# A change to a kernel

A Trainium2 kernel in Tile. Each change is traced through the code before it is run; then its result is given, and at the end why.

## The inputs

From the reference program:

~~~python
D_MODEL = 1024
BATCH = 1
SEQ = 1024
DEPTH = 1
CHUNK = 64
N_MEM = 256
MEM_HEADS = 4
MEM_HEAD_DIM = D_MODEL // MEM_HEADS
MIX_WIDTH = D_MODEL
HG_WIDTH = MIX_WIDTH // 2
HG_HEADS = 4
HG_HEAD_DIM = HG_WIDTH // HG_HEADS
SB_WIDTH = MIX_WIDTH - HG_WIDTH
SB_HEADS = 8
SB_HEAD_DIM = SB_WIDTH // SB_HEADS
SB_BLOCK = 128
D_FF = 2816
IN_COLS = 4 * HG_WIDTH + 3 * SB_WIDTH
EPS = 1e-6
kernel_name = "hybrid_hgrn2_stickbreaking_macaron_layer"
_drawn_inputs = setup_inputs
def setup_inputs(seed: int = 0) -> dict:
    key = jax.random.key(seed)
    ks = jax.random.split(key, 24)
    f32 = jnp.float32
    def w(k, shape, fan_in, gain=1.0):
        return (jax.random.normal(k, shape, f32) * (gain * fan_in ** -0.5)).astype(f32)
    def norm_gain(k, shape):
        return (1.0 + 0.02 * jax.random.normal(k, shape, f32)).astype(f32)
    return {
        "x": jax.random.normal(ks[0], (BATCH, SEQ, D_MODEL), f32),
        "mem": jax.random.normal(ks[1], (BATCH, N_MEM, D_MODEL), f32),
        "ffn1_norm": norm_gain(ks[2], (DEPTH, D_MODEL)),
        "ffn1_w_gu": w(ks[3], (DEPTH, D_MODEL, 2 * D_FF), D_MODEL),
        "ffn1_w_down": w(ks[4], (DEPTH, D_FF, D_MODEL), D_FF),
        "mix_norm": norm_gain(ks[5], (DEPTH, D_MODEL)),
        "w_in": w(ks[6], (DEPTH, D_MODEL, IN_COLS), D_MODEL),
        "hg_lb_raw": (0.5 * jax.random.normal(ks[7], (DEPTH + 1, HG_WIDTH), f32)).astype(f32),
        "hg_gnorm": norm_gain(ks[8], (DEPTH, HG_WIDTH)),
        "sb_gnorm": norm_gain(ks[9], (DEPTH, SB_WIDTH)),
        "w_out": w(ks[10], (DEPTH, MIX_WIDTH, D_MODEL), MIX_WIDTH),
        "mem_q_norm": norm_gain(ks[11], (DEPTH, D_MODEL)),
        "mem_kv_norm": norm_gain(ks[12], (DEPTH, D_MODEL)),
        "mem_w_q": w(ks[13], (DEPTH, D_MODEL, D_MODEL), D_MODEL),
        "mem_w_kv": w(ks[14], (DEPTH, D_MODEL, 2 * D_MODEL), D_MODEL),
        "mem_w_o": w(ks[15], (DEPTH, D_MODEL, D_MODEL), D_MODEL),
        "ffn2_norm": norm_gain(ks[16], (DEPTH, D_MODEL)),
        "ffn2_w_gu": w(ks[17], (DEPTH, D_MODEL, 2 * D_FF), D_MODEL),
        "ffn2_w_down": w(ks[18], (DEPTH, D_FF, D_MODEL), D_FF),
        "final_norm": norm_gain(ks[19], (D_MODEL,)),
    }
def setup_inputs(seed=0):
    import zlib
    import numpy as np
    out = dict(_drawn_inputs(seed))
    spreads = {}
    factors = {'ffn1_norm': 5.357,
     'mix_norm': 2.816,
     'hg_gnorm': 8.0,
     'sb_gnorm': 14.311,
     'mem_q_norm': 8.0,
     'mem_kv_norm': 8.0,
     'ffn2_norm': 8.0,
     'final_norm': 8.052}
    for name, (base, spread) in spreads.items():
        noise = np.random.default_rng([zlib.crc32(name.encode()), seed]).standard_normal(out[name].shape)
        drawn = base * np.exp(spread * noise) if base else spread * noise
        out[name] = __import__('jax').numpy.asarray(drawn.astype(out[name].dtype))
    for name, factor in factors.items():
        out[name] = (out[name] * factor).astype(out[name].dtype)
    return out
~~~

## The kernel

This version passes the check below. Parts that the changes do not touch are left out, as marked.

~~~python
# ... lines 1 to 4 stand in the diff
from concourse._compat import with_exitstack
F32 = mybir.dt.float32
F32R = mybir.dt.float32r
I32 = mybir.dt.int32
U32 = mybir.dt.uint32
AF = mybir.ActivationFunctionType
ALU = mybir.AluOpType
AX = mybir.AxisListType
PSUM = bass.MemoryType.PSUM
DRAM = bass.MemoryType.DRAM
P = 128
T = 1024
D = 1024
DC = D // P
H = 512
FF = 2816
FC = FF // P
NM = 256
# ... lines 23 to 25 left out
def hybrid_layer(ctx, tc, x, mem, ffn1_norm, ffn1_w_gu, ffn1_w_down, mix_norm, w_in, hg_lb_raw,
# ... lines 27 to 29 left out
    x, mem, out = x[0], mem[0], out[0]
    ffn1_w_gu, ffn1_w_down, ffn2_w_gu, ffn2_w_down = ffn1_w_gu[0], ffn1_w_down[0], ffn2_w_gu[0], ffn2_w_down[0]
    w_in, w_out, mem_w_q, mem_w_kv, mem_w_o = w_in[0], w_out[0], mem_w_q[0], mem_w_kv[0], mem_w_o[0]
    def pool(stack, name, bufs=1, space=None, side=None):
        kw = {} if space is None else {"space": space}
        if side:
            kw["side"] = side
        return stack.enter_context(tc.tile_pool(name=name, bufs=bufs, reuse_waits="tile", **kw))
    const = pool(ctx, "const")
    small = pool(ctx, "small")
    wraw = pool(ctx, "wraw", 2)
    xp = pool(ctx, "xp")
    hp = pool(ctx, "hp")
    dram = pool(ctx, "spill", 1, DRAM)
    ident = const.tile([P, P], F32, name="ident")
    nc.gpsimd.memset(ident, 0.0)
    nc.gpsimd.affine_select(out=ident, in_=ident, compare_op=ALU.not_equal, fill=1.0, base=0,
                            pattern=[[-1, P]], channel_multiplier=1)
    GF1, GMIX, GMQ, GMKV, GF2, GFIN, GHG, GSB, GLB = 0, 8, 16, 24, 32, 40, 48, 52, 56
    NG = 64
# ... lines 50 to 79 stand in the diff
        nc.tensor.matmul(ps, lh, rl, start=False, stop=False)
        nc.tensor.matmul(ps, ll, rh, start=False, stop=stop)
    def proj_steps(ps, unit, h, order=range(DC)):
        wh, wl = unit
        for n, k in enumerate(order):
            mm3(ps, (wh[:, k, :], wl[:, k, :]), h[k], n == 0, n == DC - 1)
            yield
    def proj(ps, unit, h, order=range(DC)):
        for _ in proj_steps(ps, unit, h, order):
            pass
    def interleave(main, steps, fill, units):
        done = 0
        for i, _ in enumerate(main):
            while done < (i + 1) * units // steps:
                done += 1
                next(fill, None)
        for _ in fill:
            pass
    def rsqrt(ss, n, scale, keep=""):
        ms = small.tile([P, n], F32, name=f"ms{n}")
        y = small.tile([P, n], F32, name=f"y{n}{keep}", bufs=1 if keep else 3)
        u = small.tile([P, n], F32, name=f"u{n}")
        b = small.tile([P, n], I32, name=f"b{n}")
        nc.vector.tensor_scalar(ms, ss, scale, EPS, op0=ALU.mult, op1=ALU.add)
        nc.vector.tensor_scalar(b, ms.bitcast(I32), 1, None, op0=ALU.logical_shift_right)
        nc.vector.tensor_scalar(y.bitcast(I32), b, -1.0, RSQRT_SEED, op0=ALU.mult, op1=ALU.add)
        for _ in range(3):
            nc.vector.tensor_tensor(u, y, y, op=ALU.mult)
            nc.vector.scalar_tensor_tensor(u, u, -0.5, ms, op0=ALU.mult, op1=ALU.mult)
            nc.vector.scalar_tensor_tensor(y, u, 1.5, y, op0=ALU.add, op1=ALU.mult)
        return y
    xT = {}
    def arrive(c, hf, g0, sqp, acc, lift=True):
        sq = sqp.tile([P, H], F32, name=f"sqa{hf}") if hf not in acc else sqp.tile([P, H], F32, name="sq", bufs=2)
        nc.scalar.activation(sq, xT[c, hf], AF.Square)
        if hf in acc:
            nc.gpsimd.tensor_tensor(acc[hf], acc[hf], sq, op=ALU.add)
        else:
            acc[hf] = sq
        if lift:
            lift_chunk(c, hf, g0)
    def lift_chunk(c, hf, g0):
        g = G[:, g0 + c:g0 + c + 1]
        hi = hp.tile([P, H], F32R, name=f"hh{c}_{hf}")
        lo = hp.tile([P, H], F32R, name=f"hl{c}_{hf}")
        nc.scalar.activation(hi, xT[c, hf], AF.Copy, scale=g)
        nc.vector.scalar_tensor_tensor(lo, xT[c, hf], g, hi.bitcast(F32), op0=ALU.mult, op1=ALU.subtract)
        hT[hf][c] = (hi, lo)
    def inv_rms(hf, acc, psn, tag):
        ps = psn.tile([P, H], F32, name=tag)
        for t in range(4):
            nc.tensor.matmul(ps[:, t:t + 1], acc[hf][:, t * P:(t + 1) * P], ones, start=True, stop=True)
        return rsqrt(ps[:, 0:4], 4, 1.0 / D, f"h{hf}")
    def spread(y, psn, tag, rp, name):
        ps = psn.tile([P, H], F32, name=tag)
        for t in range(4):
            nc.tensor.matmul(ps[:, t * P:(t + 1) * P], y[:, t:t + 1].broadcast_to([P, P]), ident,
                             start=True, stop=True)
        rs = rp.tile([P, H], F32, name=name)
        nc.scalar.activation(rs, ps, AF.Copy)
        return rs
# ... lines 141 to 193 stand in the diff
        nc.gpsimd.memset(halves, 0.0)
        nc.gpsimd.memset(halves[0:64, 0:1], 1.0)
        nc.gpsimd.memset(halves[64:128, 1:2], 1.0)
        swap = const.tile([P, P], F32R, name="swap")
        nc.scalar.activation(swap[:, 0:64], ident[:, 64:128], AF.Copy)
        nc.scalar.activation(swap[:, 64:128], ident[:, 0:64], AF.Copy)
        masks = {}
        for m in (1, 2, 4, 8, 16, 32, 64):
            mk = const.tile([P, P // 2], F32, name=f"mask{m}")
            nc.gpsimd.memset(mk, 1.0)
            nb = P // (2 * m)
            nc.gpsimd.affine_select(out=mk, in_=mk, compare_op=ALU.is_ge, fill=0.0, base=0,
                                    pattern=[[-2 * m, nb], [0, m]], channel_multiplier=1)
# ... lines 207 to 222 stand in the diff
            for n, (a, w) in enumerate(zip(group, rows)):
                wsl = (w[0][:, d * P:(d + 1) * P], w[1][:, d * P:(d + 1) * P])
                mm3(ps, wsl, a, n == 0, n == len(group) - 1)
                yield
            nc.vector.scalar_tensor_tensor(xT[d, hf], ps, scale, xT[d, hf], op0=ALU.mult, op1=ALU.add)
            if done:
                done(d, hf)
# ... lines 230 to 236 stand in the diff
            sc = pool(st, "fsc", 2)
            sqp = pool(st, "fsq", 1)
            psd = pool(st, "psd", 3, PSUM)
            psn = pool(st, "psnf", 1, PSUM, "right")
# ... lines 241 to 261 stand in the diff
                    proj(ps, up, hT[hf])
                    nc.vector.tensor_tensor(act[hf], act[hf], ps, op=ALU.mult)
                    a.append(split(ap, f"a{hf}", act[hf], [P, H]))
                group.append((a, down))
                if len(group) == 2:
                    last = c == FC - 1
                    for hf in range(2):
                        add_rows(psd, [g[0][hf] for g in group], [g[1] for g in group], hf, 0.5,
                                 (lambda d, hf: done(d, hf, sqp, acc)) if last else None)
                        if last:
                            tail(hf, acc, psn, psg, ap)
                    group = []
    ys, rs = [None, None], [None, None]
    def to_mixers(hf, acc, psn, psg, ap):
        for c in range(DC):
            xs[c, hf] = dram.tile([P, H], F32, name=f"xs{c}_{hf}")
            nc.sync.dma_start(out=xs[c, hf], in_=xT[c, hf])
# ... lines 279 to 285 stand in the diff
        n = 2 if pair else 1
        ps = psp.tile([P, H], F32, name=tag)
        for t in range(4):
            nc.tensor.matmul(ps[:, n * t:n * (t + 1)], sq[:, t * P:(t + 1) * P], halves if pair else ones,
                             start=True, stop=True)
        y = rsqrt(ps[:, 0:4 * n], 4 * n, 1.0 / dim)
        yield
        yield
        bc = psp.tile([P, H], F32, name=tag)
        for t in range(4):
            for e in range(n):
                w = P // n
                nc.tensor.matmul(bc[e * w:(e + 1) * w, t * P:(t + 1) * P],
                                 y[:, n * t + e:n * t + e + 1].broadcast_to([P, w]), ident, start=True, stop=True)
        yield
        return bc
    def sb_proj(p, r):
        for n, c0 in (("q", 2048 + P * p), ("k", 2560 + P * p)):
            unit = load_cols(mw, w_in, [c0])
            for hf in range(2):
# ... lines 306 to 312 stand in the diff
            for q in range(2):
                t0 = (2 * jj + q) % 4 * P
                hh = hT[jj // 2]
                for k in range(DC):
                    wh, wl = units[k // 4]
                    lhs = (hh[k][0][:, t0:t0 + P], hh[k][1][:, t0:t0 + P])
# ... lines 319 to 325 stand in the diff
                vh = v[:, q, :].rearrange("p (a b) -> p a b", b=64)[:, 0::3, :]
                vl = v[:, q, :].rearrange("p (a b) -> p a b", b=64)[:, 1:3, :]
                src = ps[:, q, 0:P].rearrange("p (e r) -> p e r", e=2)
                nc.scalar.activation(vh, src, AF.Copy, scale=y)
                nc.vector.scalar_tensor_tensor(vl, src, y, vh.bitcast(F32), op0=ALU.mult, op1=ALU.subtract)
                nc.scalar.activation(iv[:, q, :], ps[:, q, P:2 * P], AF.Copy, scale=y)
            r["v", jj] = v
            r["i", jj] = iv
    SB_PROJ_UNITS = 64
    nb_ = [0]
    def b_tile():
        nb_[0] += 1
        n = nb_[0] % 6
        if n < 4:
            return sbp.tile([P, H], F32, name="b", bufs=4)
        return xp.tile([P, H], F32, name=("x7_0", "x7_1")[n - 4])
    def sb_attend(p, r):
# ... lines 343 to 346 left out
        def z_steps(hf, e, g):
            rows = slice(64 * e, 64 * e + 64)
            for t in (2 * g, 2 * g + 1):
                width = (t + 1) * P
# ... lines 351 to 353 left out
                for s0 in ((0,) if width <= H else (H, 0)):
# ... lines 355 to 369 left out
                    nc.vector.tensor_tensor_scan(rev, rev, rev, 1.0 if carry is None else carry,
                                                 op0=ALU.mult, op1=ALU.bypass)
                    nc.vector.tensor_tensor(b[:, 0:n - 1], b[:, 0:n - 1], om[:, 1:n], op=ALU.mult)
                    if carry is not None:
                        nc.vector.tensor_tensor(b[:, n - 1:n], b[:, n - 1:n], carry, op=ALU.mult)
# ... lines 375 to 377 left out
        def turn(hf, e, g, jj):
            diag = jj == g
            tr = pst.tile([P, H], F32, name="tr")
            offs = {2 * jj: 2 * P if diag else 0, 2 * jj + 1: 0 if diag else 2 * P}
            for j in (2 * jj, 2 * jj + 1):
                for t in (2 * g, 2 * g + 1):
                    if j > t:
                        continue
# ... lines 386 to 393 stand in the diff
            nc.scalar.activation(wh[:, lo:H], tr[:, lo:H], AF.Copy)
            nc.vector.tensor_tensor(wl[:, lo:H], tr[:, lo:H], wh[:, lo:H].bitcast(F32), op=ALU.subtract)
            return wh, wl, offs
        def values(hf, e, g, jj, turned):
            wh, wl, offs = turned
            for j in (2 * jj, 2 * jj + 1):
                ws = slice(offs[j], offs[j] + 2 * P)
                vv = r["v", jj][:, j % 2, e * P:(e + 1) * P]
                oo = halfway[hf, e][:, g % 2 * 2 * P:(g % 2 + 1) * 2 * P]
                nc.tensor.matmul(oo, vv, wh[:, ws], start=j == 0 and g % 2 == 0, stop=False, skip_group_check=True)
                nc.tensor.matmul(oo, vv, wl[:, ws], start=False, stop=False, skip_group_check=True)
        def finish_head(hf, e):
# ... lines 406 to 412 stand in the diff
            if e == 0:
                halfway["sq", hf] = msc.tile([P, H], F32, name="sq")
                halfway["ob", hf] = msc.tile([P, H], F32, name="ob")
            sq, ob = halfway["sq", hf], halfway["ob", hf]
            nc.scalar.activation(sq[rows, :], o[rows, :], AF.Square)
            nc.scalar.activation(ob[rows, :], o[rows, :], AF.Copy, scale=G[rows, GSB + p:GSB + p + 1])
            yield
            if e == 1:
                bc = yield from head_rms(pst, "tr", sq, True, 64)
                mixed[4 + p, hf] = xp.tile([P, H], F32, name=f"x{4 + p}_{hf}")
                nc.vector.tensor_tensor(mixed[4 + p, hf], ob, bc, op=ALU.mult)
        yield from z_steps(*groups[0])
        for i, (hf, e, g) in enumerate(groups):
# ... lines 426 to 429 left out
            for jj in range(g + 2):
                if jj <= g:
                    turned[jj] = turn(hf, e, g, jj)
# ... lines 433 to 447 left out
            if g % 2:
                later.append(finish_head(hf, e))
        for l in later:
            yield from l
    SB_STEPS = 80
    def hg_proj(n, r):
        uq, uf, ug = [load_cols(mw, w_in, [c0 + P * n]) for c0 in (0, 512, 1536)]
        for hf in range(2):
            ps = psa.tile([P, H], F32, name="acc")
            yield from proj_steps(ps, uq, hT[hf])
            r["hq", hf] = hgp.tile([P, H], F32, name="hq", bufs=2)
            nc.vector.tensor_tensor(r["hq", hf], ps, rs[hf], op=ALU.mult)
        for hf in range(2):
            ps = psa.tile([P, H], F32, name="acc")
            yield from proj_steps(ps, uf, hT[hf])
            f = hgp.tile([P, H], F32, name="hf", bufs=2)
            k = hgp.tile([P, H], F32, name="hk", bufs=2)
            nc.vector.tensor_tensor(f, ps, rs[hf], op=ALU.mult)
            nc.scalar.activation(f, f, AF.Sigmoid)
            nc.vector.tensor_scalar(f, f, oml[:, n:n + 1], lb[:, n:n + 1], op0=ALU.mult, op1=ALU.add)
            nc.vector.tensor_scalar(k, f, -1.0, 1.0, op0=ALU.mult, op1=ALU.add)
# ... lines 469 to 475 stand in the diff
            nc.scalar.activation(sg, gs, AF.Sigmoid)
            nc.vector.scalar_tensor_tensor(gs, sg, G[:, GHG + n:GHG + n + 1], gs, op0=ALU.mult, op1=ALU.mult)
            r["hg", hf] = gs
    HG_PROJ_UNITS = 48
    def hg_attend(n, r):
        sl = [slice(j * P, (j + 1) * P) for j in range(4)]
# ... lines 482 to 488 left out
        def pair_scores(hf, m):
# ... lines 490 to 495 left out
            dst = A[hf].rearrange("p j (b h r) -> p j b h r", h=2, r=m)[:, :, :, 1, :]
            src = a[:, 0:4 * 64].rearrange("p (j b r) -> p j b r", j=4, r=m)
            mk = masks[m].bitcast(U32).unsqueeze(1).broadcast_to([P, 4, 64]).rearrange("p j (b r) -> p j b r", r=m)
            nc.vector.copy_predicated(dst, mk, src)
        for hf in range(2):
# ... lines 501 to 520 left out
        for hf in range(2):
# ... lines 522 to 529 left out
        for hf in range(2):
# ... lines 531 to 533 left out
            for j in range(4):
# ... lines 535 to 539 left out
                ns = hgp.tile([P, P], F32, name="S", bufs=2)
                if state is None:
                    nc.vector.tensor_copy(ns, ds[:, sl[j]])
                else:
                    nc.vector.scalar_tensor_tensor(ns, state, tots[hf][:, j:j + 1], ds[:, sl[j]], op0=ALU.mult, op1=ALU.add)
                state = ns
                for l in later:
                    next(l, None)
                yield
            def post(hf, o):
                sq = msc.tile([P, H], F32, name="sq")
                nc.scalar.activation(sq, o, AF.Square)
                g = r["hg", hf]
                nc.vector.tensor_tensor(g, o, g, op=ALU.mult)
                yield
                bc = yield from head_rms(pst, "tr", sq, False, P)
                mixed[n, hf] = xp.tile([P, H], F32, name=f"x{n}_{hf}")
                nc.vector.tensor_tensor(mixed[n, hf], g, bc, op=ALU.mult)
            later.append(post(hf, o))
        for l in later:
# ... lines 560 to 613 stand in the diff
    with ExitStack() as st:
        hgp = pool(st, "hgp", 1, side="right")
        msc = pool(st, "msc", 1, side="right")
        psa = pool(st, "psa", 3, PSUM)
# ... lines 618 to 657 stand in the diff
            for hf in range(2):
                for n, d in enumerate(ds_):
                    if hf == 0:
                        units.append(load_cols(wp, w_out, [d * P]))
                    ps = psa.tile([P, H], F32, name="wo")
                    proj(ps, units[n], mh_[hf], order)
                    nc.vector.tensor_tensor(xT[d, hf], xT[d, hf], ps, op=ALU.add)
                    arrive(d, hf, GMQ, sqp, acc, False)
                if ds_[-1] == DC - 1:
                    for c in range(DC):
                        lift_chunk(c, hf, GMQ)
                    rs[hf] = spread(inv_rms(hf, acc, psn, "nm"), psn, "nm", crp, f"rs{hf}")
    with ExitStack() as st:
        wp = pool(st, "wq", 4)
        psq = pool(st, "psq", 2, PSUM)
        pss = pool(st, "pss", 2, PSUM)
        psp = pool(st, "psp", 2, PSUM)
        psd = pool(st, "psdc", 2, PSUM)
        cs = st.enter_context(ExitStack())
# ... lines 677 to 679 left out
        acc = {}
        class scratch:
            @staticmethod
            def tile(shape, dtype, name, bufs=None):
                return fp.tile(shape, dtype, name="fl" if name == "sq" else "fh")
# ... lines 685 to 701 left out
        def attend(n, hf):
            kh, kl = kT[n]
            vh, vl = vm[n]
            pr = {}
            def weights(t):
                sl = slice(t * P, (t + 1) * P)
                ps = pss.tile([P, NM], F32, name="s")
                for c in range(2):
                    qh, ql = q[n, hf][c]
                    mm3(ps, (qh[:, sl], ql[:, sl]), (kh[:, c, :], kl[:, c, :]), c == 0, c == 1)
                m = small.tile([P, 1], F32, name="cm", bufs=3)
                sm = small.tile([P, 1], F32, name="cs", bufs=3)
                pr[t] = cp.tile([P, NM], F32, name="p")
                nc.vector.reduce_max(m, ps, axis=AX.X)
                nc.vector.tensor_scalar(m, m, -0.0625, None, op0=ALU.mult)
                nc.scalar.activation(pr[t], ps, AF.Exp, bias=m, scale=0.0625, accum_out=sm)
                nc.vector.reciprocal(sm, sm)
                nc.vector.tensor_scalar(pr[t], pr[t], sm, None, op0=ALU.mult)
            weights(0)
            yield
            weights(1)
            yield
            pt = [psp.tile([P, H], F32, name="pt") for _ in range(2)]
            for t in range(4):
                for c in range(2):
                    nc.tensor.transpose(pt[c][:, t * P:(t + 1) * P], pr[t][:, c * P:(c + 1) * P], ident)
                yield
                if t < 2:
                    weights(t + 2)
                    yield
            pT = [split(fp, "f", pt[c], [P, H]) for c in range(2)]
            yield
            yield
            ov[n, hf] = []
            for v in range(2):
                ps = psq.tile([P, H], F32, name="q")
                vs = slice(v * P, (v + 1) * P)
                for c in range(2):
# ... lines 740 to 748 stand in the diff
        for i, it in enumerate(items):
            fills = []
            if i + 1 < 8:
# ... lines 752 to 758 stand in the diff
    def arrive_last(d, hf, sqp, acc):
        arrive(d, hf, None, sqp, acc, False)
        nc.scalar.activation(xT[d, hf], xT[d, hf], AF.Copy, scale=G[:, GFIN + d:GFIN + d + 1])
    def finish(hf, acc, psn, psg, ap):
        y = inv_rms(hf, acc, psn, "nm")
        for t in range(4):
            for b in range(2):
                ps = psg.tile([P, H], F32, name="gu")
                for c in range(4):
                    nc.tensor.transpose(ps[:, c * P:(c + 1) * P], xT[4 * b + c, hf][:, t * P:(t + 1) * P], ident)
                ot = ap.tile([P, H], F32, name="a0h" if b else "a0l")
                if b:
                    nc.scalar.activation(ot, ps, AF.Copy, scale=y[:, t:t + 1])
                else:
                    nc.vector.tensor_scalar(ot, ps, y[:, t:t + 1], None, op0=ALU.mult)
                nc.sync.dma_start(out=out[hf * H + t * P:hf * H + (t + 1) * P, b * H:(b + 1) * H], in_=ot)
    with ExitStack() as f2:
        f2_pools = pool(f2, "wf2", 3), pool(f2, "wd2", 3), pool(f2, "psg2", 4, PSUM)
        swiglu(rs, ffn2_w_gu, ffn2_w_down, f2_pools, arrive_last, finish)
_INS = ["x", "mem", "ffn1_norm", "ffn1_w_gu", "ffn1_w_down", "mix_norm", "w_in", "hg_lb_raw", "hg_gnorm",
        "sb_gnorm", "w_out", "mem_q_norm", "mem_kv_norm", "mem_w_q", "mem_w_kv", "mem_w_o", "ffn2_norm",
        "ffn2_w_gu", "ffn2_w_down", "final_norm"]
def kernel(**inputs):
# ... lines 782 to 786 left out
    for name in _INS:
        a = np.ascontiguousarray(inputs[name])
        arrays[f"in_{name}_dram"] = a
        args.append(nc.dram_tensor(f"in_{name}_dram", a.shape, mybir.dt.from_np(a.dtype), kind="ExternalInput").ap())
    args.append(nc.dram_tensor("out_0_dram", (1, T, D), F32, kind="ExternalOutput").ap())
# ... lines 792 to 795 left out
~~~

## The check

Each version is built for the chip and then run in the instruction-level simulator with its race detector on. The run must end, and the outputs must be finite and agree with the reference within bounds. A version can fail by a data race, a semaphore race, a deadlock, NaN or inf, wrong values, a read of memory that it has not written, or a refusal by the build. The simulator fills memory that was never written with NaN and refuses most reads of bytes that still belong to an earlier tile. Tile gives a tile its slot at its first write; tiles of one tag take their slots in the order in which the code first writes them, while other ready work may be reordered; a deadlock over slots is found when the kernel is built. The race detector takes semaphore waits and drains, with what follows from them, as order. Queue order serves between TensorE's matmuls and transposes, except in the row-tile case below; on another engine it does not order a compute instruction's write after an earlier compute instruction's read, whatever the distance. It also counts as data races, when nothing orders them, two engines on one PSUM bank and 32-partition quadrant, reads included; two matmuls from different row tiles of one tiling mode into one bank and quadrant; and two Pool instructions in which different Q7 cores both read or both write the same 16 partitions, the cores being counted from each operand's start partition. A wait on an engine's compute instruction covers its earlier compute instructions. Most reads of SBUF or PSUM bytes last written under another tensor's name are refused, padding included.

## Change 1, to the kernel above

~~~diff
--- before.py
+++ after.py
@@ -1,4 +1,5 @@
 from contextlib import ExitStack
+from itertools import chain
 import concourse.bass as bass
 import concourse.tile as tile
 from concourse import mybir
@@ -50,30 +51,30 @@
     G = const.tile([P, NG], F32, name="G")
     lb = const.tile([P, 4], F32, name="lb")
     oml = const.tile([P, 4], F32, name="oml")
-    def load_gains(grow):
-        for r0, v in ((GF1, ffn1_norm[0]), (GMIX, mix_norm[0]), (GMQ, mem_q_norm[0]), (GMKV, mem_kv_norm[0]),
-                      (GF2, ffn2_norm[0]), (GFIN, final_norm), (GHG, hg_gnorm[0]), (GSB, sb_gnorm[0]), (GLB, hg_lb_raw[0]),
-                      (GLB + 4, hg_lb_raw[1])):
-            n = v.shape[0] // P
-            nc.gpsimd.dma_start(out=grow[r0:r0 + n, :], in_=v.rearrange("(a p) -> a p", p=P))
-    def split(pl, tag, src, shape=None, hi_src=None):
+    gains = [(GF1, ffn1_norm[0]), (GMIX, mix_norm[0]), (GMQ, mem_q_norm[0]), (GMKV, mem_kv_norm[0]),
+             (GF2, ffn2_norm[0]), (GFIN, final_norm), (GHG, hg_gnorm[0]), (GSB, sb_gnorm[0]), (GLB, hg_lb_raw[0]),
+             (GLB + 4, hg_lb_raw[1])]
+    def load_gain(eng, grow, r0, v):
+        n = v.shape[0] // P
+        eng.dma_start(out=grow[r0:r0 + n, :], in_=v.rearrange("(a p) -> a p", p=P))
+    def split(pl, tag, src, shape=None, eng=None, bufs=None):
         shape = shape or [P, src.shape[-1]]
-        hi = pl.tile(shape, F32R, name=tag + "h")
-        lo = pl.tile(shape, F32R, name=tag + "l")
+        hi = pl.tile(shape, F32R, name=tag + "h", bufs=bufs)
+        lo = pl.tile(shape, F32R, name=tag + "l", bufs=bufs)
         nc.scalar.activation(hi, src, AF.Copy)
-        nc.vector.tensor_tensor(lo, src, hi.bitcast(F32), op=ALU.subtract)
+        (eng or nc.vector).tensor_tensor(lo, src, hi.bitcast(F32), op=ALU.subtract)
         return hi, lo
-    def load_cols(pl, w, cols, width=P, k0=0, kn=DC):
+    def load_cols(pl, w, cols, width=P, k0=0, kn=DC, eng=None):
         n = len(cols) * width
         raw = wraw.tile([P, kn, n], F32, name="wraw")
         wv = w.rearrange("(k p) c -> p k c", p=P)
         for i, c0 in enumerate(cols):
             nc.sync.dma_start(out=raw[:, :, i * width:(i + 1) * width], in_=wv[:, k0:k0 + kn, c0:c0 + width])
-        return split(pl, "w", raw, [P, kn, n])
-    def load_rows(pl, w, r0, tag="w"):
+        return split(pl, "w", raw, [P, kn, n], eng)
+    def load_rows(pl, w, r0, tag="w", eng=None):
         raw = wraw.tile([P, D], F32, name="wraw")
         nc.sync.dma_start(out=raw, in_=w[r0:r0 + P, :])
-        return split(pl, tag, raw, [P, D])
+        return split(pl, tag, raw, [P, D], eng)
     def mm3(ps, lhs, rhs, start, stop):
         (lh, ll), (rh, rl) = lhs, rhs
         nc.tensor.matmul(ps, lh, rh, start=start, stop=False)
@@ -141,53 +142,57 @@
     hT = [[None] * DC, [None] * DC]
     f1 = ctx.enter_context(ExitStack())
     f1_pools = pool(f1, "wf", 3), pool(f1, "wd", 3), pool(f1, "psg", 4, PSUM)
+    frp = pool(f1, "frp", 1, side="right")
+    rs1, first = [None, None], []
     with ExitStack() as st:
         io = pool(st, "io", 1)
         ps0 = pool(st, "ps0", 3, PSUM)
         psn = pool(st, "psn0", 1, PSUM, "right")
-        grow = io.tile([NG, P], F32, name="grow")
+        grow = io.tile([DC, P], F32, name="grow0")
+        load_gain(nc.sync, grow, *gains[0])
+        first.append(load_cols(f1_pools[0], ffn1_w_gu, [0], eng=None))
         tok = [io.tile([P, D], F32, name=f"xt{i}") for i in range(8)]
-        load_gains(grow)
         for i in range(8):
-            (nc.sync if i % 2 == 0 else nc.scalar).dma_start(out=tok[i], in_=x[i * P:(i + 1) * P, :])
-        def columns(src, hf, c):
-            ps = ps0.tile([P, H], F32, name="tp")
-            for i in range(4):
-                nc.tensor.transpose(ps[:, i * P:(i + 1) * P], src[i][:, c * P:(c + 1) * P], ident)
-            return ps
-        sums = []
+            nc.sync.dma_start(out=tok[i], in_=x[i * P:(i + 1) * P, :])
+        gp = psn.tile([P, H], F32, name="nm")
+        nc.tensor.transpose(gp[:, 0:DC], grow, ident[0:DC, 0:DC])
+        nc.vector.tensor_copy(G[:, 0:DC], gp[:, 0:DC])
+        lifts = []
+        for hf in range(2):
+            for c in range(DC):
+                ps = ps0.tile([P, H], F32, name="tp")
+                for i in range(4):
+                    nc.tensor.transpose(ps[:, i * P:(i + 1) * P], tok[4 * hf + i][:, c * P:(c + 1) * P], ident)
+                g = G[:, GF1 + c:GF1 + c + 1]
+                hi = hp.tile([P, H], F32R, name=f"hh{c}_{hf}")
+                lo = hp.tile([P, H], F32R, name=f"hl{c}_{hf}")
+                lifted = nc.scalar.activation(hi, ps, AF.Copy, scale=g)
+                nc.vector.scalar_tensor_tensor(lo, ps, g, hi.bitcast(F32), op0=ALU.mult, op1=ALU.subtract)
+                hT[hf][c] = (hi, lo)
+                xT[c, hf] = xp.tile([P, H], F32, name=f"x{c}_{hf}")
+                if c % 3:
+                    nc.vector.tensor_copy(xT[c, hf], ps)
+                else:
+                    nc.scalar.activation(xT[c, hf], ps, AF.Copy)
+            if hf == 0:
+                first.append(load_cols(f1_pools[0], ffn1_w_gu, [FF], eng=nc.gpsimd))
+            else:
+                first.append(load_rows(f1_pools[1], ffn1_w_down, 0, "d", eng=nc.gpsimd))
+            lifts.append(lifted.ins)
         for hf in range(2):
             ss = small.tile([P, 4], F32, name="ss4", bufs=2)
             for i in range(4):
-                junk = io.tile([P, D], F32, name="xsc", bufs=4)
-                nc.scalar.activation(junk, tok[4 * hf + i], AF.Square, accum_out=ss[:, i:i + 1])
-            sums.append(ss)
-        for hf in range(2):
-            ss = sums[hf]
-            scaled = [io.tile([P, D], F32, name="xsc", bufs=4) for _ in range(4)]
-            y = rsqrt(ss, 4, 1.0 / D)
-            if hf == 0:
-                gp = psn.tile([P, H], F32, name="nm")
-                nc.tensor.transpose(gp[:, 0:NG], grow, ident[0:NG, 0:NG])
-                nc.vector.tensor_copy(G, gp[:, 0:NG])
-            for i in range(4):
-                nc.vector.tensor_scalar(scaled[i], tok[4 * hf + i], y[:, i:i + 1], None, op0=ALU.mult)
-            for c in range(DC):
-                ps = columns(scaled, hf, c)
-                g = G[:, GF1 + c:GF1 + c + 1]
-                hi = hp.tile([P, H], F32R, name=f"hh{c}_{hf}")
-                lo = hp.tile([P, H], F32R, name=f"hl{c}_{hf}")
-                nc.scalar.activation(hi, ps, AF.Copy, scale=g)
-                nc.vector.scalar_tensor_tensor(lo, ps, g, hi.bitcast(F32), op0=ALU.mult, op1=ALU.subtract)
-                hT[hf][c] = (hi, lo)
-        for hf in range(2):
-            for c in range(DC):
-                ps = columns(tok[4 * hf:4 * hf + 4], hf, c)
-                xT[c, hf] = xp.tile([P, H], F32, name=f"x{c}_{hf}")
-                if c % 2:
-                    nc.vector.tensor_copy(xT[c, hf], ps)
-                else:
-                    nc.scalar.activation(xT[c, hf], ps, AF.Copy)
+                junk = io.tile([P, D], F32, name="xsc", bufs=2)
+                with tc.issue_after(lifts[hf]):
+                    nc.scalar.activation(junk, tok[4 * hf + i], AF.Square, accum_out=ss[:, i:i + 1])
+            rs1[hf] = spread(rsqrt(ss, 4, 1.0 / D), psn, "nm", frp, f"fr{hf}")
+        grow = io.tile([NG, P], F32, name="grow")
+        nc.gpsimd.memset(grow, 0.0)
+        for r0, v in gains[1:]:
+            load_gain(nc.gpsimd, grow, r0, v)
+        gp = psn.tile([P, H], F32, name="nm")
+        nc.tensor.transpose(gp[:, 0:NG], grow, ident[0:NG, 0:NG])
+        nc.vector.tensor_copy(G[:, DC:NG], gp[:, DC:NG])
         ones = const.tile([P, 1], F32, name="ones")
         nc.gpsimd.memset(ones, 1.0)
         halves = const.tile([P, 2], F32, name="halves")
@@ -207,16 +212,48 @@
             nc.gpsimd.affine_select(out=mk, in_=mk, compare_op=ALU.is_ge, fill=0.0, base=m - 1,
                                     pattern=[[2 * m, nb], [0, m]], channel_multiplier=-1)
             masks[m] = mk
+    def lower_bound(after):
         mx = small.tile([P, 4], F32, name="lbm")
         e0 = small.tile([P, 8], F32, name="lbe")
         nc.vector.tensor_tensor(mx, G[:, GLB:GLB + 4], G[:, GLB + 4:GLB + 8], op=ALU.max)
         for r in range(2):
             nc.vector.tensor_tensor(e0[:, 4 * r:4 * r + 4], G[:, GLB + 4 * r:GLB + 4 * r + 4], mx, op=ALU.subtract)
-        nc.scalar.activation(e0, e0, AF.Exp)
+        with tc.issue_after(after):
+            nc.scalar.activation(e0, e0, AF.Exp)
         nc.vector.tensor_tensor(mx, e0[:, 0:4], e0[:, 4:8], op=ALU.add)
         nc.vector.reciprocal(mx, mx)
         nc.vector.tensor_tensor(lb, e0[:, 0:4], mx, op=ALU.mult)
         nc.vector.tensor_scalar(oml, lb, -1.0, 1.0, op0=ALU.mult, op1=ALU.add)
+    ms = {}
+    def normalise_memory(psp, tag, ap):
+        tok = []
+        for i in range(2):
+            mt = wraw.tile([P, D], F32, name="wraw")
+            nc.sync.dma_start(out=mt, in_=mem[i * P:(i + 1) * P, :])
+            ss = small.tile([P, 2], F32, name="mss", bufs=2)
+            for b in range(2):
+                junk = psp.tile([P, H], F32, name=tag)
+                nc.scalar.activation(junk, mt[:, b * H:(b + 1) * H], AF.Square, accum_out=ss[:, b:b + 1])
+            nc.vector.tensor_tensor(ss[:, 0:1], ss[:, 0:1], ss[:, 1:2], op=ALU.add)
+            nc.vector.tensor_scalar(mt, mt, rsqrt(ss[:, 0:1], 1, 1.0 / D), None, op0=ALU.mult)
+            tok.append(mt)
+            yield
+        for j in range(4):
+            ps = psp.tile([P, 2, NM], F32, name=tag)
+            for c in range(2):
+                for i in range(2):
+                    nc.tensor.transpose(ps[:, c, i * P:(i + 1) * P], tok[i][:, (2 * j + c) * P:(2 * j + c + 1) * P], ident)
+            hi, lo = (ap.tile([P, H], F32R, name=n) for n in ("a0h", "a0l"))
+            for c in range(2):
+                g = G[:, GMKV + 2 * j + c:GMKV + 2 * j + c + 1]
+                cols = slice(c * NM, (c + 1) * NM)
+                nc.scalar.activation(hi[:, cols], ps[:, c, :], AF.Copy, scale=g)
+                nc.vector.scalar_tensor_tensor(lo[:, cols], ps[:, c, :], g, hi[:, cols].bitcast(F32),
+                                               op0=ALU.mult, op1=ALU.subtract)
+            for k, t in (("h", hi), ("l", lo)):
+                ms[k, j] = dram.tile([P, H], F32, name=f"ms{k}{j}")
+                nc.sync.dma_start(out=ms[k, j], in_=t.bitcast(F32))
+            yield
     def add_rows_steps(psd, group, rows, hf, scale, done=None):
         for d in range(DC):
             ps = psd.tile([P, H], F32, name="dn")
@@ -230,7 +267,7 @@
     def add_rows(*args):
         for _ in add_rows_steps(*args):
             pass
-    def swiglu(rs, w_gu, w_down, pools, done, tail):
+    def swiglu(rs, w_gu, w_down, pools, done, tail, first=None):
         wp, dp, psg = pools
         with ExitStack() as st:
             ap = pool(st, "af", 4)
@@ -241,21 +278,28 @@
             acc = {}
             group = []
             for c in range(FC):
-                gate = load_cols(wp, w_gu, [c * P])
-                up = load_cols(wp, w_gu, [FF + c * P])
-                down = load_rows(dp, w_down, c * P, "d")
+                if c == 0 and first:
+                    gate, up, down = first
+                else:
+                    eng = nc.gpsimd if first and c == 1 else None
+                    gate = load_cols(wp, w_gu, [c * P], eng=eng)
+                    up = load_cols(wp, w_gu, [FF + c * P], eng=eng)
+                    down = load_rows(dp, w_down, c * P, "d", eng=eng)
                 act = []
                 for hf in range(2):
                     ps = psg.tile([P, H], F32, name="gu")
                     proj(ps, gate, hT[hf])
                     s = sc.tile([P, H], F32, name="s")
-                    if rs:
-                        nc.vector.tensor_tensor(s, ps, rs[hf], op=ALU.mult)
-                        nc.scalar.activation(s, s, AF.Silu)
-                        nc.gpsimd.tensor_tensor(s, s, rs[hf], op=ALU.mult)
-                    else:
-                        nc.scalar.activation(s, ps, AF.Silu)
+                    nc.vector.tensor_tensor(s, ps, rs[hf], op=ALU.mult)
+                    silu = nc.scalar.activation(s, s, AF.Silu)
+                    if first and (c, hf) == (8, 0):
+                        lower_bound(silu.ins)
+                    nc.gpsimd.tensor_tensor(s, s, rs[hf], op=ALU.mult)
                     act.append(s)
+                if first and c == 10:
+                    side = normalise_memory(psg, "gu", ap)
+                if first and c >= 10:
+                    next(side, None)
                 a = []
                 for hf in range(2):
                     ps = psg.tile([P, H], F32, name="gu")
@@ -279,7 +323,7 @@
         ys[hf] = inv_rms(hf, acc, psn, "nm")
         rs[hf] = spread(ys[hf], psn, "nm", xp, f"x3_{hf}")
     xs = {}
-    swiglu(None, ffn1_w_gu, ffn1_w_down, f1_pools, lambda d, hf, sqp, acc: arrive(d, hf, GMIX, sqp, acc), to_mixers)
+    swiglu(rs1, ffn1_w_gu, ffn1_w_down, f1_pools, lambda d, hf, sqp, acc: arrive(d, hf, GMIX, sqp, acc), to_mixers, first)
     f1.close()
     mixed = {}
     def head_rms(psp, tag, sq, pair, dim):
@@ -306,7 +350,7 @@
                 ps = psa.tile([P, H], F32, name="acc")
                 yield from proj_steps(ps, unit, hT[hf])
                 nc.vector.tensor_tensor(ps, ps, rs[hf], op=ALU.mult)
-                r[n, hf] = split(sbp, f"s{n}{hf}", ps, [P, H])
+                r[n, hf] = split(sbk, f"s{n}{hf}", ps, [P, H])
         units = [load_cols(mw, w_in, [3072 + P * p, 1024 + P * p], k0=k0, kn=4) for k0 in (0, 4)]
         for jj in range(4):
             ps = psa.tile([P, 2, 2 * P], F32, name="acc")
@@ -319,7 +363,7 @@
                     mm3(ps[:, q, :], lhs, (wh[:, k % 4, :], wl[:, k % 4, :]), k == 0, k == DC - 1)
                     if k % 2:
                         yield
-            v = sbp.tile([P, 2, 2 * P], F32R, name=f"v{jj}")
+            v = sbk.tile([P, 2, 2 * P], F32R, name=("v0h", "v0l", "v1h", "v1l")[jj])
             iv = hgp.tile([P, 2, P], F32, name=f"i{jj}")
             for q in range(2):
                 y = ys[jj // 2][:, (2 * jj + q) % 4:(2 * jj + q) % 4 + 1]
@@ -386,8 +430,8 @@
                     c0 = offs[j] + (t % 2) * P
                     nc.tensor.transpose(tr[:, c0:c0 + P], w[hf, e, t, j // 4][:, j % 4 * P:j % 4 * P + P], ident)
             lo = P if diag else 0
-            wh = sbp.tile([P, H], F32R, name="wh", bufs=2)
-            wl = sbp.tile([P, H], F32R, name="wl", bufs=2)
+            wh = sbk.tile([P, H], F32R, name="wh", bufs=2)
+            wl = sbk.tile([P, H], F32R, name="wl", bufs=2)
             if diag:
                 nc.gpsimd.memset(wh[:, 0:P].bitcast(F32), 0.0)
                 nc.gpsimd.memset(wl[:, 0:P].bitcast(F32), 0.0)
@@ -406,7 +450,7 @@
             o = halfway[hf, e]
             rows = slice(64 * e, 64 * e + 64)
             other = slice(64 - 64 * e, 128 - 64 * e)
-            low = sbp.tile([P, H], F32R, name="wh", bufs=2)
+            low = sbk.tile([P, H], F32R, name="wh", bufs=2)
             nc.scalar.activation(low[other, :], o[other, :], AF.Copy)
             yield
             nc.tensor.matmul(o, swap[other, :], low[other, :], start=False, stop=True, skip_group_check=True)
@@ -469,7 +513,7 @@
             r["hf", hf], r["hk", hf] = f, k
         for hf in range(2):
             ps = psa.tile([P, H], F32, name="acc")
-            yield from proj_steps(ps, ug, hT[hf])
+            yield from proj_steps(ps, ug, hT[hf], (2, 3, 0, 1, 4, 5, 6, 7))
             gs = hgp.tile([P, H], F32, name="hg", bufs=2)
             sg = hgp.tile([P, H], F32, name="hA", bufs=2)
             nc.vector.tensor_tensor(gs, ps, rs[hf], op=ALU.mult)
@@ -560,54 +604,41 @@
             yield from l
     HG_STEPS = 30
     kT, vm = {}, {}
-    def memory(kvp, wp, mp):
-        ss = small.tile([P, 2], F32, name="ss2")
-        tok = []
-        mh = mp.tile([P, DC, NM], F32R, name="mh")
-        ml = mp.tile([P, DC, NM], F32R, name="ml")
-        for i in range(2):
-            mt = mp.tile([P, D], F32, name="mt")
-            nc.sync.dma_start(out=mt, in_=mem[i * P:(i + 1) * P, :])
-            junk = wraw.tile([P, D], F32, name="wraw")
-            nc.scalar.activation(junk, mt, AF.Square, accum_out=ss[:, i:i + 1])
-            y = rsqrt(ss[:, i:i + 1], 1, 1.0 / D)
-            nc.vector.tensor_scalar(mt, mt, y, None, op0=ALU.mult)
-            for b in range(2):
-                ps = psa.tile([P, H], F32, name="acc")
-                for c in range(4):
-                    nc.tensor.transpose(ps[:, c * P:(c + 1) * P], mt[:, (4 * b + c) * P:(4 * b + c + 1) * P], ident)
-                for c in range(4):
-                    g = G[:, GMKV + 4 * b + c:GMKV + 4 * b + c + 1]
-                    dst = slice(i * P, (i + 1) * P)
-                    src = ps[:, c * P:(c + 1) * P]
-                    nc.scalar.activation(mh[:, 4 * b + c, dst], src, AF.Copy, scale=g)
-                    nc.vector.scalar_tensor_tensor(ml[:, 4 * b + c, dst], src, g, mh[:, 4 * b + c, dst].bitcast(F32),
-                                                   op0=ALU.mult, op1=ALU.subtract)
-                yield
-        mT = [(mh[:, c, :], ml[:, c, :]) for c in range(DC)]
+    mT = []
+    def load_memory():
+        pair = []
+        for k in "hl":
+            tiles = []
+            for j in range(4):
+                t = hp.tile([P, H], F32R, name=f"h{k}{2 + j % 2}_{j // 2}")
+                nc.sync.dma_start(out=t.bitcast(F32), in_=ms[k, j])
+                tiles.append(t)
+            pair.append(tiles)
+        mT.extend(tuple(t[c // 2][:, c % 2 * NM:(c % 2 + 1) * NM] for t in pair) for c in range(DC))
+    def memory():
         for c in range(0, DC, 2):
             ps = psa.tile([P, 2, NM], F32, name="acc")
             for i in range(2):
-                unit = load_cols(wp, mem_w_kv, [(c + i) * P])
+                unit = load_cols(mw, mem_w_kv, [(c + i) * P])
                 yield from proj_steps(ps[:, i, :], unit, mT)
-            kT[c // 2] = split(kvp, f"k{c // 2}", ps, [P, 2, NM])
+            kT[c // 2] = split(sbk, ("sq0", "sq1", "sk0", "sk1")[c // 2], ps, [P, 2, NM])
         for c in range(4):
-            units = [load_cols(wp, mem_w_kv, [D + c * NM], width=NM, k0=k0, kn=4) for k0 in (0, 4)]
+            units = [load_cols(mw, mem_w_kv, [D + c * NM], width=NM, k0=k0, kn=4) for k0 in (0, 4)]
             ps = psa.tile([P, 2, NM], F32, name="acc")
             for i in range(2):
                 for k in range(DC):
                     wh, wl = units[k // 4]
-                    mm3(ps[:, i, :], (mh[:, k, i * P:(i + 1) * P], ml[:, k, i * P:(i + 1) * P]),
-                        (wh[:, k % 4, :], wl[:, k % 4, :]), k == 0, k == DC - 1)
+                    hi, lo = (t[:, i * P:(i + 1) * P] for t in mT[k])
+                    mm3(ps[:, i, :], (hi, lo), (wh[:, k % 4, :], wl[:, k % 4, :]), k == 0, k == DC - 1)
                     yield
-            vm[c] = split(kvp, f"v{c}", ps, [P, 2, NM])
-    KV_UNITS = 132
+            vm[c] = split(sbk, ("v0", "v1", "w", "w")[c], ps, [P, 2, NM], bufs=2 if c > 1 else None)
+    KV_UNITS = 128
     mh_ = [[None] * DC, [None] * DC]
-    def regroup(c, hf):
+    def regroup(c, hf, eng=nc.vector):
         hi = hp.tile([P, H], F32R, name=f"hh{c}_{hf}")
         lo = hp.tile([P, H], F32R, name=f"hl{c}_{hf}")
         nc.scalar.activation(hi, mixed[c, hf], AF.Copy)
-        nc.vector.tensor_tensor(lo, mixed[c, hf], hi.bitcast(F32), op=ALU.subtract)
+        eng.tensor_tensor(lo, mixed[c, hf], hi.bitcast(F32), op=ALU.subtract)
         mh_[hf][c] = (hi, lo)
         xT[c, hf] = xp.tile([P, H], F32, name=f"x{c}_{hf}")
         nc.sync.dma_start(out=xT[c, hf], in_=xs[c, hf])
@@ -618,40 +649,36 @@
         psz = pool(st, "psz", 2, PSUM)
         pst = pool(st, "pst", 2, PSUM)
         pso = pool(st, "pso", 1, PSUM)
-        sbs = st.enter_context(ExitStack())
-        mw = pool(sbs, "mw", 3)
-        sbp = pool(sbs, "sbp", 1)
+        kvs = ctx.enter_context(ExitStack())
+        sbk = pool(kvs, "sbk", 1)
+        mw = pool(st, "mw", 3)
+        sbp = pool(st, "sbp", 1)
         r = {}
         for _ in sb_proj(0, r):
             pass
         for p in range(4):
-            interleave(sb_attend(p, r), SB_STEPS, hg_proj(p, r), HG_PROJ_UNITS)
             if p < 3:
+                interleave(sb_attend(p, r), SB_STEPS, hg_proj(p, r), HG_PROJ_UNITS)
                 nr = {}
                 interleave(hg_attend(p, r), HG_STEPS, sb_proj(p + 1, nr), SB_PROJ_UNITS)
                 r = nr
-        sbs.close()
-        kvs = ctx.enter_context(ExitStack())
-        kvp = pool(kvs, "kvp", 1)
-        kw = st.enter_context(ExitStack())
-        kwp = pool(kw, "wkv", 2)
-        mp = pool(kw, "mp", 1)
-        def tail_fill():
-            yield from memory(kvp, kwp, mp)
-        for c in (4, 0, 5, 1, 6, 2, 7):
+            else:
+                interleave(sb_attend(p, r), SB_STEPS, hg_proj(p, r), HG_PROJ_UNITS)
+                load_memory()
+        for c in (4, 0, 5, 1, 6, 7):
             for hf in range(2):
-                regroup(c, hf)
-        interleave(hg_attend(3, r), HG_STEPS, tail_fill(), KV_UNITS)
-        kw.close()
-    order = (4, 0, 5, 1, 6, 2, 7, 3)
+                regroup(c, hf, nc.gpsimd)
+        interleave(hg_attend(3, r), HG_STEPS, memory(), KV_UNITS)
+    order = (4, 0, 5, 1, 6, 7, 2, 3)
     crp = pool(ctx, "crp", 1, side="right")
     with ExitStack() as st:
         wp = pool(st, "wo", 3)
         sqp = pool(st, "osq", 1)
         psa = pool(st, "psw", 4, PSUM)
         psn = pool(st, "psnw", 1, PSUM, "right")
-        for hf in range(2):
-            regroup(3, hf)
+        for c in (2, 3):
+            for hf in range(2):
+                regroup(c, hf)
         acc = {}
         for ds_ in ((0, 1), (2, 3, 4), (5, 6, 7)):
             units = []
@@ -740,9 +767,6 @@
                     mm3(ps, (vh[:, c, vs], vl[:, c, vs]), pT[c], c == 0, c == 1)
                 ov[n, hf].append(split(fp, "f", ps, [P, H]))
                 yield
-        def both(*gens):
-            for g in gens:
-                yield from g
         items = [(n, hf) for n in range(4) for hf in range(2)]
         for _ in q_proj(0, 0):
             pass
@@ -752,7 +776,7 @@
                 fills.append(q_proj(*items[i + 1]))
             if i:
                 fills.append(o_proj(*items[i - 1]))
-            interleave(attend(*it), 12, both(*fills), 16 * len(fills))
+            interleave(attend(*it), 12, chain(*fills), 16 * len(fills))
         for _ in o_proj(*items[7]):
             pass
     kvs.close()
~~~

### Trace

1. The diff, in order.
 - `chain` is imported. `load_gains` becomes a list plus `load_gain(eng, ...)`. `split`, `load_cols` and `load_rows` gain `eng`, and `split` gains `bufs`.
 - The prologue now has `frp`, `rs1` and `first`. `grow0` [8,128] feeds G[:, 0:8], lifts come straight from the raw tokens, squares sit under `issue_after`, and a second `grow` [64,128] feeds G[:, 8:64].
 - `lower_bound(after)` is deferred to c=8 of the first feed-forward block.
 - `normalise_memory` is a generator using tags "wraw" (2 slots), "gu" (4 banks) and "a0h"/"a0l", with DRAM tiles `ms`.
 - `swiglu` takes `first`, always multiplies by `rs`, and steps the generator from c=10.
 - The mixer moves `s..`, `v..`, `wh`, `wl` into `sbk`; `ug` uses a new order of k.
 - `memory` reads `mT` from reloaded `hp` tiles and writes kT/vm under `sbk` tags. `regroup` takes an engine, and `order` changes.
 - `both` becomes `chain`.

2. Gains. Are all rows of both `grow` tiles written before the transposes? `load_gain(nc.sync, grow, *gains[0])` writes rows 0 to 7 of an 8-row tile, and `ident[0:DC, 0:DC]` matches. The second tile is cleared by `nc.gpsimd.memset(grow, 0.0)`, then rows 8 to 63 are loaded; the last entry is at GLB+4 = 60 with 4 rows, ending at 64. G receives columns 0:8 and 8:64. Every column has a writer.

3. PSUM in the prologue. `psg` 4, `ps0` 3 and `psn0` 1 make 8 banks. Tag "nm" has one slot, first written by gp, spread 0, spread 1, gp in turn; each is evacuated by `tensor_copy` or by the Copy in `spread` before the next. No cycle.

4. First feed-forward values. The lift is now g·x without the row scale. `s` becomes rs·gate, then SiLU, then times `rs[hf]` on Pool in SBUF, then times the up product, so the row scale appears once in each factor. `rs1` is filled before `swiglu` is called. The second call already passed `rs`. The algebra holds.

5. Pool operands. `(eng or nc.vector).tensor_tensor(lo, src, hi.bitcast(F32), ...)` with `eng=nc.gpsimd` has `src` = `raw` or `mixed`, both in SBUF. The calls whose source is PSUM (`split(sbk, ..., ps, ...)`) leave `eng` at None and go to VectorE. The Trainium skill's PSUM page bars GpSimd from PSUM, and no new Pool operand lies there.

6. "wraw" in the prologue. Three loads, gate 0, up 0 and down 0, pass through two slots. Each raw tile has two readers, the ACT copy and the subtract, and neither needs a later "wraw" tile. The third takes a slot once the first has been split. It advances.

7. "wraw" in the generator. `wraw = pool(ctx, "wraw", 2)` gives two slots to that name. `load_cols` and `load_rows` write `raw` under "wraw", and `normalise_memory` writes `mt = wraw.tile([P, D], F32, name="wraw")`. How long does each `mt` live? It is appended to `tok`, and every j in `range(4)` runs `nc.tensor.transpose(..., tok[i][...], ident)` for i = 0 and 1. Both tiles live until the transposes of j=3.

8. The trips by hand. `if first and c >= 10: next(side, None)` comes after the gate projections and before the up projections.
 - c=10: gate, up and down raws pass through the two slots. The first `next` writes mt0, taking a slot, say A, and stops at the first yield.
 - c=11: three raws pass through B alone, each freed by its split. The second `next` writes mt1, which takes B once down 11 is split. Both slots now belong to `tok`.
 - c=12: `gate = load_cols(wp, w_gu, [c * P], eng=eng)` writes a new "wraw" tile, the next first write of that tag. It needs the release of mt0 or mt1.
 - The third `next`, j=0, stands later in c=12; j=1 is in c=13, j=2 in c=14, j=3 in c=15.

9. Could the four j steps run ahead of gate 12, since other ready work may be reordered? Their PSUM tile is `psp.tile([P, 2, NM], F32, name=tag)` with psp = `psg` and tag = "gu". Tiles of a tag are first written in code order. At c=12 the two gate tiles `ps = psg.tile([P, H], F32, name="gu")` come before the j=0 tile, and `proj(ps, gate, hT[hf])` needs gate 12 as weights. So j=0 waits for gate 12's matmuls, those for the split of gate 12's raw, and that for a "wraw" slot. The slots wait for j=3, which is also behind the "gu" tiles of c=13, 14 and 15. The circle closes.

10. Is there a spare slot or a second name? `mt` carries no `bufs` override, and the shape changes nothing: `raw` of [P,8,128] and [P,1024] are both 4096 bytes per partition. The scaling `nc.vector.tensor_scalar(mt, mt, rsqrt(...))` is in place, so no copy outlives `mt`. FC = 2816/128 = 22, so c=12 is reached. The second `swiglu` passes no `first` and is not affected.

11. Other places, briefly. "a0h"/"a0l" have 4 slots: c=12 and 13 would use two `ms` tiles and two a tiles, and the `ms` tiles free after their stores. `load_memory` reads `ms[k, j]` under `hp` names h{h,l}2/3_{0,1}; the reordered `ug` reads k=2,3 before the rest, and `regroup` skips 2 and 3 until `memory` is done. KV_UNITS: 4·2·8 + 4·2·8 = 128. The `order` tuple names all eight chunks. None of these precedes step 9.

12. Weighing. The wait circle over "wraw" is set by slot counts and code order, so it holds on every schedule, and slot deadlocks are found at build, ahead of any simulated value. The forecast is a deadlock at c=12 of the first feed-forward block: gate 12's raw tile waits for `mt`, whose last transposes wait for gate 12.

Verdict before the run: it deadlocks (chance of passing: 4 in 100).

### Result

The version deadlocked.

~~~text
DeadlockException: Deadlock detected!
Tile wraw_2891 (needed by I-2892, InstDMACopy from kernel.py::72) is waiting for a slot of tag 'wraw' (without tag= or offset=, a tile's tag is its name) of pool 'wraw' (bufs=2); all of that tag's slots are held by wraw_2517, wraw_2678.
If the tiles on a line above must be live at the same time, raise bufs= for their tag or give some of them another tag.
  line 816, in kernel: with tile.TileContext(nc) as tc:
~~~

## Trying a fix

Steps 7 to 9 found this fault. `wraw_2517` and `wraw_2678` fit mt0 and mt1, which hold both slots (bufs=2), and `wraw_2891`, written by I-2892, fits gate 12's raw tile. A repair can give the two `mt` lifetimes other slots. The `fsq` pool's four [P, H] slots are idle until the last down projection.

~~~diff
--- before.py
+++ after.py
@@ -226,15 +226,18 @@
         nc.vector.tensor_scalar(oml, lb, -1.0, 1.0, op0=ALU.mult, op1=ALU.add)
     ms = {}
-    def normalise_memory(psp, tag, ap):
+    def normalise_memory(psp, tag, ap, sqp):
         tok = []
         for i in range(2):
-            mt = wraw.tile([P, D], F32, name="wraw")
-            nc.sync.dma_start(out=mt, in_=mem[i * P:(i + 1) * P, :])
+            mt = [sqp.tile([P, H], F32, name=f"sqa{i}"), sqp.tile([P, H], F32, name="sq", bufs=2)]
+            for b in range(2):
+                nc.sync.dma_start(out=mt[b], in_=mem[i * P:(i + 1) * P, b * H:(b + 1) * H])
             ss = small.tile([P, 2], F32, name="mss", bufs=2)
             for b in range(2):
                 junk = psp.tile([P, H], F32, name=tag)
-                nc.scalar.activation(junk, mt[:, b * H:(b + 1) * H], AF.Square, accum_out=ss[:, b:b + 1])
+                nc.scalar.activation(junk, mt[b], AF.Square, accum_out=ss[:, b:b + 1])
             nc.vector.tensor_tensor(ss[:, 0:1], ss[:, 0:1], ss[:, 1:2], op=ALU.add)
-            nc.vector.tensor_scalar(mt, mt, rsqrt(ss[:, 0:1], 1, 1.0 / D), None, op0=ALU.mult)
+            y = rsqrt(ss[:, 0:1], 1, 1.0 / D)
+            for b in range(2):
+                nc.vector.tensor_scalar(mt[b], mt[b], y, None, op0=ALU.mult)
             tok.append(mt)
             yield
@@ -243,5 +246,6 @@
             for c in range(2):
                 for i in range(2):
-                    nc.tensor.transpose(ps[:, c, i * P:(i + 1) * P], tok[i][:, (2 * j + c) * P:(2 * j + c + 1) * P], ident)
+                    k0 = (2 * j + c) % 4 * P
+                    nc.tensor.transpose(ps[:, c, i * P:(i + 1) * P], tok[i][j // 2][:, k0:k0 + P], ident)
             hi, lo = (ap.tile([P, H], F32R, name=n) for n in ("a0h", "a0l"))
             for c in range(2):
@@ -298,5 +302,5 @@
                     act.append(s)
                 if first and c == 10:
-                    side = normalise_memory(psg, "gu", ap)
+                    side = normalise_memory(psg, "gu", ap, sqp)
                 if first and c >= 10:
                     next(side, None)
~~~

The memory rows now take `sqa0`, `sqa1` and the two `sq` slots, so the weight loads keep both `wraw` slots. The four transposing steps end at c=15, and `arrive` first needs those slots at c=21. Tags and sizes match its own, so SBUF does not grow. The half index j // 2 and the offset cover all eight chunks. The remaining risk is a later fault in the reloaded memory tiles or the shared `sbk` names, which the build had not passed. Chance of passing: 84 in 100.

The patched version passed the check.

The run confirms that with `mt` in `sqa0`, `sqa1` and the two `sq` slots the kernel builds, and its outputs agree with the reference; it was not run on a chip. The patch cures the fault: the circle over "wraw" is gone. It keeps the whole change, giving up only the single load and single scaling of each `mt`, which become two by halves. The generator that `swiglu` steps now takes no "wraw" tile.

## Why change 1 failed

The deciding rule is in the check text: tiles of one tag are first written in code order, so the "gu" tile of j=0 cannot pass the gate "gu" tiles of c=12, which wait for gate 12's raw tile. With both "wraw" slots held across a `yield`, no schedule is left. The kernel before the change kept `mt` under a tag of its own in pool `mp`, apart from the weight loads, and transposed each before the next.

On a chip. The build stops while the instructions are being ordered, so no program exists and nothing reaches a chip.

The trace in hindsight. The forecast was right. Steps 7 to 9 decided it, and they hold. Step 5 is wrong in one detail: `mixed` does not pass through the quoted line of `split` but through `eng.tensor_tensor` in `regroup`. Its operands lie in SBUF there too, so the step's conclusion stands. The message's `bufs=2`, its two holders and a waiting DMA in `load_cols` agree. Recounted: FC = 2816/128 = 22, KV_UNITS = 64 + 64 = 128, raw and `mt` 4096 bytes per partition each. The prologue doubts of steps 2, 3 and 6 and the reload of step 11 were not run in the failing version; the patched version keeps those lines as they stand and passed.

To carry over. When a generator stepped inside a loop takes tiles from a tag that the loop also uses, count the slots it holds across each `yield`, and check whether its releasing instructions stand behind the loop's next tile of that tag or of the PSUM tag they share.
